# A change to a kernel

A Trainium2 kernel in raw Bass. Each change is traced through the code before it is run; then its result is given, and at the end why.

## The inputs

From the reference program:

~~~python
D_MODEL = 2048
BATCH = 1
SEQ = 512
DEPTH = 2
DEC_BATCH = 8
DEC_SEQ = 8
PAST_LEN = 2048
PAGE_SIZE = 128
N_MIXERS = 2
NORM_EPS = 1e-6
DA_HEAD_DIM = 128
DA_V_DIM = 2 * DA_HEAD_DIM
DA_HEADS = D_MODEL // DA_V_DIM
DA_QK_WIDTH = DA_HEADS * 2 * DA_HEAD_DIM
DA_WIDTH = DA_HEADS * DA_V_DIM
DA_LAYER_INDEX = 1
LAMBDA_INIT = 0.8 - 0.6 * math.exp(-0.3 * (DA_LAYER_INDEX - 1))
Q_BLOCK = 128
RET_HEADS = 8
RET_K_DIM = D_MODEL // RET_HEADS
RET_V_DIM = 2 * RET_K_DIM
RET_QK_WIDTH = RET_HEADS * RET_K_DIM
RET_WIDTH = RET_HEADS * RET_V_DIM
RET_CHUNK = 128
ROPE_BASE = 10000.0
kernel_name = 'hybrid_diffattn_retention_step'
_drawn_inputs = setup_inputs
def setup_inputs(seed: int = 0) -> dict:
    key = jax.random.key(seed)
    ks = jax.random.split(key, 20)
    f = jnp.float32
    n_pages = PAST_LEN // PAGE_SIZE
    n_used = DEC_BATCH * n_pages
    n_phys = n_used + (n_used + 3) // 4
    in_attn = 2 * DA_QK_WIDTH + 2 * DA_WIDTH
    in_ret = 2 * RET_QK_WIDTH + 2 * RET_WIDTH
    def gain(k, n):
        return 1.0 + 0.05 * jax.random.normal(k, (n,), f)
    page_table = jax.random.permutation(ks[5], n_phys)[:n_used].reshape(DEC_BATCH, n_pages).astype(jnp.int32)
    return {
        'x_prompt': jax.random.normal(ks[0], (BATCH, SEQ, D_MODEL), f),
        'x_sample': jax.random.normal(ks[1], (DEC_BATCH, DEC_SEQ, D_MODEL), f),
        'cache_k': jax.random.normal(ks[2], (n_phys, PAGE_SIZE, DA_HEADS, 2 * DA_HEAD_DIM), f),
        'cache_v': jax.random.normal(ks[3], (n_phys, PAGE_SIZE, DA_HEADS, DA_V_DIM), f),
        'page_table': page_table,
        'state_ret': 0.5 * jax.random.normal(ks[4], (DEC_BATCH, RET_HEADS, RET_K_DIM, RET_V_DIM), f),
        'norm_pre_attn': gain(ks[6], D_MODEL),
        'w_in_attn': jax.random.normal(ks[7], (D_MODEL, in_attn), f) * D_MODEL ** -0.5,
        'lambda_q1': 0.1 * jax.random.normal(ks[8], (DA_HEAD_DIM,), f),
        'lambda_k1': 0.1 * jax.random.normal(ks[9], (DA_HEAD_DIM,), f),
        'lambda_q2': 0.1 * jax.random.normal(ks[10], (DA_HEAD_DIM,), f),
        'lambda_k2': 0.1 * jax.random.normal(ks[11], (DA_HEAD_DIM,), f),
        'subln_w_attn': gain(ks[12], DA_V_DIM),
        'w_out_attn': jax.random.normal(ks[13], (DA_WIDTH, D_MODEL), f) * DA_WIDTH ** -0.5,
        'norm_post_attn': gain(ks[14], D_MODEL),
        'norm_pre_ret': gain(ks[15], D_MODEL),
        'w_in_ret': jax.random.normal(ks[16], (D_MODEL, in_ret), f) * D_MODEL ** -0.5,
        'w_out_ret': jax.random.normal(ks[17], (RET_WIDTH, D_MODEL), f) * RET_WIDTH ** -0.5,
        'norm_post_ret': gain(ks[18], D_MODEL),
    }
def setup_inputs(seed=0):
    import zlib
    import numpy as np
    out = dict(_drawn_inputs(seed))
    spreads = {}
    factors = {}
    for name, (base, spread) in spreads.items():
        noise = np.random.default_rng([zlib.crc32(name.encode()), seed]).standard_normal(out[name].shape)
        drawn = base * np.exp(spread * noise) if base else spread * noise
        out[name] = jnp.asarray(drawn.astype(out[name].dtype))
    for name, factor in factors.items():
        out[name] = (out[name] * factor).astype(out[name].dtype)
    return out
~~~

## The kernel

This version passes the check below. Parts that the changes do not touch are left out, as marked.

~~~python
import concourse.bass as bass
from concourse import mybir
from contextlib import ExitStack
import math
import numpy as np
D = 2048
SEQ = 512
NB, NQ = 8, 8
SMP = NB * NQ
T = SEQ + SMP
HALF = T // 2
PAST, PAGE = 2048, 128
# ... lines 13 to 17 left out
KT = D // 128
CH = 4
NCH = KT // CH
TILES = [(t, min(128, T - 128 * t)) for t in range(5)]
MASKED = -1e30
HC = 128 + 128 + 64 + 64 + 8 + 1 + 2
# ... lines 24 to 35 left out
    row = np.arange(SMP)
# ... lines 37 to 49 left out
    rope = np.concatenate([np.cos(ang), np.sin(ang)], 1)
# ... lines 51 to 68 left out
class Stage:
    def __init__(self, kind, /, **a):
        self.kind, self.a, self.upto = kind, a, {}
def adds(s):
# ... lines 73 to 80 stand in the diff
        i = a["i"]
        return {**({"w_used": 1} if i % 8 == 7 else {}), **({"proj0_full": 1} if i == 27 else {})}
    if k == "evacuate":
# ... lines 84 to 97 stand in the diff
        "load_bias_prompt": {"bias_prompt_in": 16}, "load_bias_sample": {"bias_sample_in": 16},
        "load_head": {"head_in": 16},
        "scores": {"full4": 1, "full5": 1, "drained4": 1, "drained5": 1, "max_ready": 1, "exp_ready": 1, "p_ready": 1},
        "p_transpose": {"full7": 1, "drained7": 1},
        "pv": {"full7": 1, "drained7": 1, "o_var": 1, "o_rstd": 1, "o_normed": 1},
# ... lines 103 to 145 left out
def project_step(out, i0, w, cols, coef, kinds, inserts, n0, last, krow=0):
    for i in range(32):
        n = n0 * NCH + i // 8
        if i % 8 == 0 and n == 0:
            for m in (0, 1):
                out.append(Stage("load_w", slot=m, **i0(m)))
            out.append(Stage("split_w", slot=0))
            out.append(Stage("load_w", slot=0, **i0(2)))
        for s in inserts.get(i, []):
            out.append(s)
        out.append(Stage("project", i=i))
        if i % 8 == 2 and not (last and i // 8 == NCH - 1):
            out.append(Stage("split_w", slot=(n + 1) % 2))
            if i0(n + 3) is not None:
                out.append(Stage("load_w", slot=(n + 1) % 2, **i0(n + 3)))
        if i == 28:
            out.append(Stage("evacuate", cb=0, **kinds))
    for s in inserts.get(32, []):
        out.append(s)
    out.append(Stage("evacuate", cb=1, **kinds))
# ... lines 166 to 192 left out
def merge(*ds):
    out = {}
    for d in ds:
        for i, s in d.items():
            out.setdefault(i, []).extend(s)
    return out
def attention_pair(first, project, last=False):
# ... lines 200 to 210 left out
        return dict(w="in0", row=c * CH, cols=(s % 4) * D + (s // 4) * 256, coef=512)
    for s in range(8):
        hh, kind = divmod(s, 4)
        ins = {}
# ... lines 215 to 235 left out
    if project:
        out.append(Stage("carry"))
# ... lines 238 to 256 stand in the diff
    cols = [(0, 256), (D, 256), (2 * D, 512), (2 * D + 256, 512), (4 * D, 512), (4 * D + 256, 512)]
    cols[4], cols[5] = (2 * D + 2 * D, 512), (2 * D + 2 * D + 256, 512)
    def chunk(n):
# ... lines 260 to 262 left out
        return dict(w="in1", row=c * CH, cols=cols[s][0], coef=cols[s][1])
    for s in range(6):
        ins = {}
        if s in (3, 4):
# ... lines 267 to 280 stand in the diff
    for t in range(5):
        out.append(Stage("gate", t=t))
        out.append(Stage("store_ret", t=t))
# ... lines 284 to 293 stand in the diff
        return Segment([Stage("relay_area")] + stages)
# ... lines 295 to 315 left out
def hybrid_step_kernel(nc, x_prompt, x_sample, cache_k, cache_v, page_table, state_ret, norm_pre_attn, w_in_attn,
# ... lines 317 to 321 left out
    MUL, ADD, SUB, MAX = ALU.mult, ALU.add, ALU.subtract, ALU.max
    segs, sem_names = plan()
# ... lines 324 to 326 left out
    gated0_d = nc.dram_tensor("gated_attention", (D, T), f32, kind="Internal").ap()
    gated1_d = nc.dram_tensor("gated_retention", (2 * D, T), f32, kind="Internal").ap()
    x1_d = nc.dram_tensor("x_between_layers", (T, D), f32, kind="Internal").ap()
    weights = {"in0": w_in_attn, "in1": w_in_ret, "out0": w_out_attn, "out1": w_out_ret}
    weights = {k: v.rearrange("(k p) n -> p k n", p=128) for k, v in weights.items()}
    gated = {"out0": gated0_d.rearrange("(k p) t -> p k t", p=128), "out1": gated1_d.rearrange("(k p) t -> p k t", p=128)}
    ck = cache_k.rearrange("n s h d -> n s (h d)")
    cv = cache_v.rearrange("n s h d -> n s (h d)")
    xp, xs = x_prompt.rearrange("b s d -> (b s) d"), x_sample.rearrange("b s d -> (b s) d")
# ... lines 336 to 342 left out
    ctx = ExitStack()
    with ctx:
        def sb(name, shape, dt=f32):
            return ctx.enter_context(nc.sbuf_tensor(name, shape, dt))
        XH, XL = sb("XH", [128, KT, T], f32r), sb("XL", [128, KT, T], f32r)
        WR = sb("WR", [128, 2, CH, 256])
# ... lines 349 to 351 left out
        wpre = sb("wpre", [128, 2, KT])
# ... lines 353 to 359 left out
        used = [0]
        def lay(name, shape, dt=f32):
            n = int(np.prod(shape[1:]))
            lo = used[0]
            used[0] += n
            assert used[0] <= AREA, (name, used[0])
            a = area[0:shape[0], lo:lo + n]
            if dt is not f32:
                a = a.bitcast(dt)
            if len(shape) == 3:
                a = a.rearrange("p (a b) -> p a b", a=shape[1])
            if len(shape) == 4:
                a = a.rearrange("p (a b c) -> p a b c", a=shape[1], b=shape[2])
            return a
# ... lines 374 to 393 left out
        used[0] = 0
        rope, hc = lay("rope_sb", [128, 2 * T]), lay("hc", [128, HC])
# ... lines 396 to 399 left out
        qd, kd, sT = lay("qd", [128, 2, 128]), lay("kd", [128, 256]), lay("sT", [128, 128])
        qz, kz, gt = lay("qz", [128, 2, T]), lay("kz", [SMP, NB, 256]), lay("gt", [128, 2, 4 * 128])
# ... lines 402 to 410 stand in the diff
        wpost_in, wpost_free = ctx.enter_context(nc.semaphore("wpost_in")), ctx.enter_context(nc.semaphore("wpost_free"))
        rows_in = ctx.enter_context(nc.semaphore("rows_in"))
        rope_in = ctx.enter_context(nc.semaphore("rope_in"))
        setup_done = ctx.enter_context(nc.semaphore("setup_done"))
        lam_exp = ctx.enter_context(nc.semaphore("lam_exp"))
        lam_dot = ctx.enter_context(nc.semaphore("lam_dot"))
        starts_done = ctx.enter_context(nc.semaphore("starts_done"))
        sp_passed = ctx.enter_context(nc.semaphore("sp_passed"))
        pe_passed = ctx.enter_context(nc.semaphore("pe_passed"))
        chain_sem = {e: ctx.enter_context(nc.semaphore(f"{e}_order")) for e in ("dve", "act", "pool")}
# ... lines 421 to 434 left out
            def done(self, name):
                v = self.start[name] + self.stage.upto.get(name, 0)
                if name in self.seg.total and self.seg.times > 1:
                    v = self.i * self.seg.total[name] + v
                return v
            def before(self, name):
                return self.done(name) - self.own.get(name, 0)
# ... lines 442 to 454 left out
            def link(self, ins):
                self.n += 1
                ins.then_inc(self.sem, 1)
                v = self.start + self.n
                if self.seg is not None and self.seg.times > 1:
                    v = self.i * self.ROOM + v
                self.eng.wait_ge(self.sem, v)
        def run(eng, cnt, order, do):
            for seg in segs:
                def body(i):
                    cnt.enter(seg, i)
                    if order:
                        order.enter(seg, i)
                    for s in seg.stages:
                        f = do.get(s.kind)
                        if f:
                            cnt.at(s)
                            f(i + seg.first if seg.times > 1 else seg.first, **s.a)
                    if order:
                        order.leave()
                if seg.times > 1:
                    with eng.Fori(0, seg.times) as i:
                        body(i)
                else:
                    body(0)
                cnt.leave()
                if order:
                    order.left()
# ... lines 483 to 490 left out
                eng.nop().then_inc(sem[n], START[n])
# ... lines 492 to 498 stand in the diff
        block = ctx.enter_context(nc.Block())
        @block.sync
        def _(sp):
# ... lines 502 to 507 left out
            with nc.allow_non_contiguous_dma("small vectors, once"):
                for n, w in enumerate((norm_pre_attn, norm_pre_ret)):
                    sp.dma_start(wpre[:, n, :], w.rearrange("(k p) -> p k", p=128)).then_inc(const_in, 16)
                sp.dma_start(subln[:], subln_w_attn.rearrange("(e p) -> p e", p=128)).then_inc(const_in, 16)
            for n, v in enumerate((lambda_q1, lambda_k1, lambda_q2, lambda_k2)):
                sp.dma_start(njunk[:, n * 128:(n + 1) * 128], v.partition_broadcast(128)).then_inc(const_in, 16)
            sp.wait_ge(page_table_in, 16)
            def stand_apart():
                if c.seg.times > 1:
                    sp.sem_inc(sp_passed, 1)
            def load_w(g, slot, w, row, cols, coef):
                sp.wait_ge(sem["w_lo"], c.before("w_lo"))
# ... lines 520 to 532 stand in the diff
                    stand_apart()
                    page = sp.value_load(pt[0:1, b * PAGES + p:b * PAGES + p + 1], min_val=0, max_val=src.shape[0] - 1)
# ... lines 535 to 544 left out
            def row_tables(g):
# ... lines 546 to 560 left out
            def load_rope(g):
                sp.dma_start(rope[:], rope_d).then_inc(rope_in, 16)
            def load_state(g, b):
                for n in ("full6", "drained4", "drained5", "full5"):
                    sp.wait_ge(sem[n], c.before(n))
                    stand_apart()
# ... lines 567 to 590 stand in the diff
            begin(pe, PE_NAMES)
# ... lines 592 to 597 left out
            def tr(out, a, n=128):
                return nc.tensor.matmul(out, a, ident[0:n, 0:n], start=True, stop=True, is_transpose=True, skip_group_check=True)
            def project(g, i):
                chunk, cb, k = i // 8, (i // 4) % 2, i % 4
                slot, kt = chunk % 2, chunk * CH + k
                if i % 8 == 0:
                    pe.wait_ge(sem["w_lo"], c.before("w_lo"))
                if i == 0:
                    pe.wait_ge(sem["x_lo"], c.before("x_lo"))
# ... lines 607 to 679 left out
                pe.wait_ge(sem["e_rows"], c.before("e_rows"))
# ... lines 681 to 755 left out
            def rs_state(g, b):
# ... lines 757 to 764 left out
            def rs_out(g):
                pe.wait_ge(sem["full5"], c.before("full5"))
                pe.nop().then_inc(sem["full6"], 1)
            def gate(g, t):
# ... lines 769 to 772 left out
                pe.sem_inc(pe_passed, 1)
# ... lines 774 to 801 stand in the diff
            def copy(out, in_, scale=1.0):
                return nc.scalar.activation(out, in_, ACT.Copy, scale=scale)
# ... lines 804 to 808 left out
            def split_w(g, slot):
                act.wait_ge(sem[f"w_in{slot}"], c.before(f"w_in{slot}"))
# ... lines 811 to 820 stand in the diff
                act.wait_ge(sem[full], c.before(full))
                if kind == "+":
                    return
                f, extra = ACT.Copy, None
                if kind == "g":
                    act.wait_ge(sem["drained7"], c.before("drained7"))
                    act.wait_ge(sem["carried"], c.before("carried"))
                    dst, f, extra = sg[:, cb, :], ACT.Silu, sgN[:, hh * 2 + cb, :]
                elif kind == "gr":
                    for n in ("drained4", "drained5"):
                        act.wait_ge(sem[n], c.before(n))
                    dst, f = rsg[:, hh * 2 + cb, :], ACT.Silu
                elif kind in ("q", "k"):
# ... lines 834 to 837 left out
                    dst = (qT if kind == "q" else kT)[hh][:, cb, :]
# ... lines 839 to 865 left out
                        ins.then_inc(sem["exp_ready"], 1)
                        act.wait_ge(sem["exp_ready"], c.done("exp_ready"))
# ... lines 868 to 912 left out
                nc.scalar.activation(sN[:], sN[:], ACT.Exp, bias=ebias[:, 4:5], accum_out=lsum[:, 4:5]).then_inc(sem["e_rows"], 1)
                act.wait_ge(sem["e_rows"], c.done("e_rows"))
# ... lines 915 to 937 left out
            def rs_out(g):
# ... lines 939 to 941 left out
            def store_state_p(g):
# ... lines 943 to 945 left out
            def store_state(g, b):
# ... lines 947 to 950 left out
            def store_ret(g, t):
                n, R = 4 + t % 2, TILES[t][1]
# ... lines 953 to 996 stand in the diff
        @block.vector
        def _(dve):
            c, o = Count(), Order(dve, "dve")
            v = nc.vector
            def variance(ss, n):
                return v.tensor_scalar(ss, ss, 1.0 / n, EPS, MUL, ADD)
# ... lines 1003 to 1007 left out
            for n in range(2):
                o.link(v.tensor_tensor_reduce(out=njunk[:, 512:640], in0=njunk[:, n * 256:n * 256 + 128],
                                              in1=njunk[:, n * 256 + 128:n * 256 + 256], scale=1.0, scalar=0.0, op0=MUL, op1=ADD,
                                              accum_out=small[:, n:n + 1]))
# ... lines 1012 to 1015 left out
            v.tensor_scalar(subln[:], subln[:], 1.0 - LAMBDA_INIT, None, MUL).then_inc(setup_done, 1)
            dve.wait_ge(setup_done, 2)
            o.start = o.n
            def row_tables(g):
# ... lines 1020 to 1022 left out
                o.link(v.memset(qrow[:], 0.0))
            def split_w(g, slot):
# ... lines 1025 to 1034 stand in the diff
                    full = "w_used" if cb else "proj0_full"
                    dve.wait_ge(sem[full], c.before(full))
                    dst = yT[:, hh * 2 + cb, :]
                    o.link(v.tensor_tensor(dst[:, 0:HALF], bank[2 * cb][:, 0:HALF], dst[:, 0:HALF], ADD))
                    v.tensor_tensor(dst[:, HALF:T], bank[2 * cb + 1][:, 0:HALF], dst[:, HALF:T], ADD).then_inc(sem[f"proj{cb}_drained"], 1)
# ... lines 1040 to 1056 left out
                dve.wait_ge(sem["exp_ready"], c.done("exp_ready"))
# ... lines 1058 to 1076 left out
                dve.wait_ge(sem["proj0_drained"], c.before("proj0_drained"))
                dve.wait_ge(sem["proj1_drained"], c.before("proj1_drained"))
# ... lines 1079 to 1124 left out
                dve.wait_ge(sem["e_rows"], c.done("e_rows"))
# ... lines 1126 to 1154 left out
            def carry(g):
                for n in ("proj0_drained", "proj1_drained", "drained7", "full6", "full7"):
                    dve.wait_ge(sem[n], c.before(n))
                for hh in range(2):
                    o.link(v.tensor_copy(qS[:, 2 * hh:2 * hh + 2, :], qT[hh][:, :, SEQ:T]))
                    o.link(v.tensor_copy(kS[:, 2 * hh:2 * hh + 2, :], kT[hh][:, :, SEQ:T]))
# ... lines 1161 to 1166 stand in the diff
                dve.wait_ge(rope_in, 16)
                for n in ("full4", "full5"):
                    dve.wait_ge(sem[n], c.before(n))
                dst = (rqT, rkT)[which]
# ... lines 1171 to 1178 left out
            def ret_scores(g, c_):
# ... lines 1180 to 1204 left out
            def ret_norm(g, t):
                R = TILES[t][1]
# ... lines 1207 to 1209 left out
                variance(rst[0:R, 0:1], 512).then_inc(sem["o_var"], 1)
                dve.wait_ge(sem["o_var"], c.done("o_var"))
                dve.wait_ge(sem["o_rstd"], c.done("o_rstd"))
                v.tensor_scalar(oN[0:R, t, :], oN[0:R, t, :], rst[0:R, 1:2], None, MUL).then_inc(sem["o_normed"], 1)
                dve.wait_ge(sem["o_normed"], c.done("o_normed"))
            def rs_scores(g):
                dve.wait_ge(sem["full6"], c.before("full6"))
# ... lines 1217 to 1223 stand in the diff
                                           hc[:, 256:320].rearrange("p (b i) -> p b i", i=8), MUL))
                dve.wait_ge(sem["full5"], c.done("full5"))
# ... lines 1226 to 1233 left out
            def rs_state(g, b):
                dve.wait_ge(sem[f"state_out{b % 2}"], c.before(f"state_out{b % 2}"))
                for e in range(2):
                    dve.wait_ge(sem[f"full{4 + e}"], c.done(f"full{4 + e}"))
                    cols = slice(e * 512, (e + 1) * 512)
                    v.scalar_tensor_tensor(out=Sout[:, b % 2, cols], in0=Sin[:, b % 3, cols], scalar=hc[:, 394:395],
                                           in1=bank[4 + e][:, :], op0=MUL, op1=ADD).then_inc(sem[f"drained{4 + e}"], 1)
                    dve.wait_ge(sem[f"drained{4 + e}"], c.done(f"drained{4 + e}"))
            def gate(g, t):
                n, R = 4 + t % 2, TILES[t][1]
                for m in ("proj0_drained", "proj1_drained", f"gt_out{t % 2}"):
                    dve.wait_ge(sem[m], c.before(m))
                dve.wait_ge(sem[f"full{n}"], c.done(f"full{n}"))
                v.tensor_tensor(gt[:, t % 2, :].rearrange("p (k t) -> p k t", k=4)[:, :, 0:R],
# ... lines 1248 to 1289 stand in the diff
            begin(pool, POOL_NAMES)
# ... lines 1291 to 1294 left out
            def rsqrt(out, a, name, R=128, n=1):
                nc.gpsimd.tensor_tensor(out, a, power[0:R, 0:n], ALU.pow).then_inc(sem[name], 1)
            def pv(g, hp, qb, back):
                pool.wait_ge(sem["o_var"], c.done("o_var"))
                rsqrt(pst[:, 7:8], pst[:, 6:7], "o_rstd")
            def sample_end(g):
                pool.wait_ge(sem["drained7"], c.done("drained7"))
                rsqrt(rsS[:], rsS[:], "s_rstd", n=128)
            def ret_norm(g, t):
# ... lines 1304 to 1318 stand in the diff
_OUTS = [(1, SEQ, D), (NB, NQ, D), (1, SEQ, HEADS, 256), (1, SEQ, HEADS, 256), (1, HEADS, 256, 512),
         (NB, NQ, HEADS, 256), (NB, NQ, HEADS, 256), (NB, HEADS, 256, 512)]
def kernel(**inputs):
# ... lines 1322 to 1327 left out
    for name in _INS:
        a = _np.ascontiguousarray(inputs[name])
        arrays[f"in_{name}"] = a
        args.append(nc.dram_tensor(f"in_{name}", a.shape, _mybir.dt.from_np(a.dtype), kind="ExternalInput").ap())
    for i, shape in enumerate(_OUTS):
        args.append(nc.dram_tensor(f"out_{i}", shape, _mybir.dt.float32, kind="ExternalOutput").ap())
# ... lines 1334 to 1336 left out
~~~

## The check

Each version is built for the chip and then run in the instruction-level simulator with its race detector on. The run must end, and the outputs must be finite and agree with the reference within bounds. A version can fail by a data race, a semaphore race, a deadlock, NaN or inf, wrong values, a read of memory that it has not written, or a refusal by the build. The simulator fills memory that was never written with NaN and refuses most reads of bytes that still belong to an earlier tile.

## Change 1, to the kernel above

~~~diff
--- before.py
+++ after.py
@@ -73,8 +73,10 @@
     k, a = s.kind, s.a
     if k in ("relay_area", "load_rope", "row_tables"):
         return {}
-    if k == "load_w" or k == "load_g":
+    if k == "load_w":
         return {f"w_in{a['slot']}": 16}
+    if k == "load_g":
+        return {"gated_in": 16}
     if k == "split_w" or k == "split_g":
         return {"w_hi": 1, "w_lo": 1}
     if k == "project":
@@ -84,14 +86,11 @@
         return {f"proj{a['cb']}_drained": 1}
     if k == "rope":
         return {"rotated": 1}
-    if k == "norm_tile":
-        st = a["stage"]
-        out = {"x_in": 16}
-        if st:
-            out |= {"y_full": 1, "y_drained": 1, "y_var": 1, "y_rstd": 1, "x_sum": 1}
-        if st < 2:
-            out |= {"x_var": 1, "x_rstd": 1, "x_normed": 1, "xt_full": 1, "x_hi": 1, "x_lo": 1}
-        return out
+    if k == "y_tile":
+        return {"x_in": 16, "y_full": 1, "y_sq": 1, "y_var": 1, "y_rstd": 1, "y_used": 1, "x_sum": 1}
+    if k == "x_tile":
+        return {**({} if a["stage"] else {"x_in": 16}),
+                "x_sq": 1, "x_var": 1, "x_rstd": 1, "x_normed": 1, "xt_full": 1, "x_hi": 4, "x_lo": 1}
     if k == "store_x":
         return {"x_out": 16}
     table = {
@@ -238,19 +237,16 @@
     return out
 def outer_projection(w, krow, add):
     out = []
-    for k in range(2):
-        out.append(Stage("load_g", slot=k, layer=w, row=krow + k))
-    for k in range(KT):
-        out.append(Stage("split_g", slot=k % 2, kt=k))
-        if k + 2 < KT:
-            out.append(Stage("load_g", slot=k % 2, layer=w, row=krow + k + 2))
+    for k in range(0, KT, CH):
+        out.append(Stage("load_g", layer=w, row=krow + k, kt=k))
     def chunk(n):
         if n >= 8 * NCH:
             return None
         s, c = divmod(n, NCH)
         return dict(w=w, row=krow + c * CH, cols=s * 256, coef=0)
     for s in range(8):
-        project_step(out, chunk, w, 0, 0, dict(kind="+" if add else "y", hh=s), {}, s, s == 7)
+        project_step(out, chunk, w, 0, 0, dict(kind="+" if add else "y", hh=s),
+                     {8 * n: [Stage("split_g", kt=n * CH + k) for k in range(CH)] for n in range(NCH)} if s == 0 else {}, s, s == 7)
     return out
 def retention_head():
     out = [Stage("load_head")] + [Stage("load_state", b=b) for b in range(3)]
@@ -267,14 +263,14 @@
             ins = merge(ins, {2 + 2 * j: [Stage("natural", what="r", hh=s - 3, j=j)] for j in range(3)})
         if s == 4:
             for c in range(4):
-                ins = merge(ins, {8 + 6 * c: [Stage("ret_scores", c=c)], 10 + 6 * c: [Stage("ret_out", c=c)],
-                                  12 + 6 * c: [Stage("ret_state", c=c)], min(32, 14 + 6 * c): [Stage("ret_norm", t=c)]})
+                ins = merge(ins, {8 + 6 * c: [Stage("ret_scores", c=c)], 11 + 6 * c: [Stage("ret_out", c=c)],
+                                  12 + 6 * c: [Stage("ret_state", c=c)], 13 + 6 * c: [Stage("ret_norm", t=c)]})
         if s == 5:
-            ins = merge(ins, {0: [Stage("store_state_p"), Stage("rs_scores")], 3: [Stage("rs_intra")]})
+            ins = merge(ins, {0: [Stage("store_state_p"), Stage("rs_scores")], 7: [Stage("rs_intra")]})
             for b in range(NB):
-                ins = merge(ins, {4 + 3 * b: [Stage("rs_state", b=b)],
-                                  6 + 3 * b: [Stage("store_state", b=b)] + ([Stage("load_state", b=b + 3)] if b + 3 < NB else [])})
-            ins = merge(ins, {27: [Stage("rs_out")], 28: [Stage("ret_norm", t=4)]})
+                ins = merge(ins, {8 + 5 * b // 2: [Stage("rs_state", b=b)],
+                                  10 + 5 * b // 2: [Stage("store_state", b=b)] + ([Stage("load_state", b=b + 3)] if b + 3 < NB else [])})
+            ins = merge(ins, {28: [Stage("rs_out")], 29: [Stage("ret_norm", t=4)]})
         project_step(out, chunk, "in1", 0, 0, dict(kind=["q", "k", "v", "v", "g", "g"][s] + "r", hh=s % 2), ins, s, s == 5)
         if s < 2:
             out.append(Stage("rope", which=s))
@@ -284,10 +280,13 @@
     return out
 def norm_segment(stage):
     out = []
-    for t in range(5):
-        out.append(Stage("norm_tile", t=t, stage=stage))
-        if stage:
-            out.append(Stage("store_x", t=t, stage=stage))
+    for t in range(6):
+        if stage and t < 5:
+            out.append(Stage("y_tile", t=t, stage=stage))
+        if stage and t:
+            out.append(Stage("store_x", t=t - 1, stage=stage))
+        if stage < 2 and t:
+            out.append(Stage("x_tile", t=t - 1, stage=stage))
     return out
 def plan():
     def relaid(stages):
@@ -402,9 +401,12 @@
         rjunk, rst = lay("rjunk", [128, 512]), lay("rst", [128, 4])
         used[0] = 0
         yT = lay("yT", [128, KT, T])
-        xt, yn, njunk, wpost = lay("xt", [128, D]), lay("yn", [128, D]), lay("njunk", [128, D]), lay("wpost", [128, D])
-        nst = lay("nst", [128, 8])
-        bank = [ctx.enter_context(nc.psum_tensor(f"bank{i}", [128, 512], f32)) for i in range(8)]
+        gstage = lay("gstage", [128, KT, T])
+        used[0] = KT * T
+        xt, yn, njunk, wpost = lay("xt", [128, 2, D]), lay("yn", [128, 2, D]), lay("njunk", [128, D]), lay("wpost", [128, D])
+        nst = lay("nst", [128, 2, 4])
+        low, high = [ctx.enter_context(nc.psum_tensor(n, [128, 4, 512], f32)) for n in ("low_banks", "high_banks")]
+        bank = [(low, high)[i // 4][:, i % 4, :] for i in range(8)]
         sem = {n: ctx.enter_context(nc.semaphore(n)) for n in sem_names}
         const_in = ctx.enter_context(nc.semaphore("const_in"))
         page_table_in = ctx.enter_context(nc.semaphore("page_table_in"))
@@ -492,7 +494,7 @@
         PE_NAMES = [n for n in sem_names if n.startswith("full") or n in
                     ("w_used", "proj0_full", "y_full", "xt_full", "pv_done")]
         SP_NAMES = [n for n in sem_names if "_in" in n]
-        ACT_NAMES = [n for n in sem_names if "_out" in n] + ["w_hi", "exp_ready", "e_rows", "y_drained", "x_normed", "x_hi",
+        ACT_NAMES = [n for n in sem_names if "_out" in n] + ["w_hi", "exp_ready", "e_rows", "y_sq", "x_sq", "x_normed", "x_hi",
                                                             "proj0_drained", "proj1_drained"]
         POOL_NAMES = ["o_rstd", "s_rstd", "y_rstd", "x_rstd"]
         DVE_NAMES = [n for n in sem_names if n not in PE_NAMES + SP_NAMES + ACT_NAMES + POOL_NAMES]
@@ -520,13 +522,11 @@
                 stand_apart()
                 col = bass.ds(g * coef + cols, 256) if coef else slice(cols, cols + 256)
                 sp.dma_start(WR[:, slot, :, :], weights[w][:, row:row + CH, col]).then_inc(sem[f"w_in{slot}"], 16)
-            def load_g(g, slot, layer, row):
-                sp.wait_ge(sem["w_lo"], c.before("w_lo"))
+            def load_g(g, layer, row, kt):
                 for n in ("gated_out", "gs_out") if layer == "out0" else ("gt_out0", "gt_out1"):
                     sp.wait_ge(sem[n], c.before(n))
-                stand_apart()
-                sp.dma_start(WR[:, slot, :, :].rearrange("p a b -> p (a b)")[:, 0:T], gated[layer][:, row, :]
-                             ).then_inc(sem[f"w_in{slot}"], 16)
+                sp.wait_ge(sem["w_lo"], c.before("w_lo"))
+                sp.dma_start(gstage[:, kt:kt + CH, :], gated[layer][:, row:row + CH, :]).then_inc(sem["gated_in"], 16)
             def load_cache(src, ring, name, freed):
                 def f(g, b, p):
                     sp.wait_ge(sem[freed(p)], c.before(freed(p)))
@@ -567,24 +567,28 @@
                 sp.dma_start(Sin[:, b % 3, :].rearrange("p (e v) -> p e v", e=2),
                              st_in[bass.ds(g + b * HEADS, 1), :, :, :].rearrange("a p e v -> p (a e) v")
                              ).then_inc(sem[f"state_in{b % 3}"], 16)
-            def norm_tile(g, t, stage):
+            def load_x(t, src):
                 R = TILES[t][1]
-                if stage and t == 0:
-                    sp.wait_ge(sem["proj1_drained"], c.before("proj1_drained"))
-                    stand_apart()
+                sp.dma_start(xt[0:R, t % 2, :], src if src is not None else (xp[t * 128:t * 128 + R, :] if t < 4 else xs)
+                             ).then_inc(sem["x_in"], 16)
+            def y_tile(g, t, stage):
+                R = TILES[t][1]
+                if t == 0:
+                    for n in ("proj1_drained", "x_sum", "w_lo"):
+                        sp.wait_ge(sem[n], c.before(n))
                     sp.dma_start(wpost[:], (norm_post_attn, norm_post_ret)[stage - 1].partition_broadcast(128)).then_inc(wpost_in, 16)
-                if stage < 2:
-                    sp.wait_ge(sem["x_hi"], c.before("x_hi"))
-                    sp.wait_ge(sem["x_lo"], c.before("x_lo"))
                 sp.wait_ge(sem["x_out"], c.before("x_out"))
-                if stage == 0:
-                    sp.wait_ge(sem["x_normed"], c.before("x_normed"))
-                src = x1_d[t * 128:t * 128 + R, :] if stage == 2 else (xp[t * 128:t * 128 + R, :] if t < 4 else xs)
-                sp.dma_start(xt[0:R, :], src).then_inc(sem["x_in"], 16)
+                sp.wait_ge(sem["x_normed"], c.before("x_normed"))
+                load_x(t, x1_d[t * 128:t * 128 + R, :] if stage == 2 else None)
+            def x_tile(g, t, stage):
+                if not stage:
+                    if t > 1:
+                        sp.wait_ge(sem["x_normed"], c.before("x_normed") - 1)
+                    load_x(t, None)
             run(sp, c, None, dict(relay_area=all_done(sp, c), load_w=load_w, load_g=load_g, load_k=load_cache(ck, Kr, "k", lambda p: f"full{4 + p % 2}"),
                                   load_v=load_cache(cv, Vr, "v", lambda p: "pv_done"), load_bias_sample=load_bias_sample,
                                   load_bias_prompt=load_bias_prompt, load_head=load_head, load_state=load_state,
-                                  norm_tile=norm_tile, load_rope=load_rope, row_tables=row_tables))
+                                  y_tile=y_tile, x_tile=x_tile, load_rope=load_rope, row_tables=row_tables))
         @block.tensor
         def _(pe):
             c = Count()
@@ -774,28 +778,26 @@
                 for j in range(4):
                     last = tr(bank[n][:, j * 128:j * 128 + R], oN[0:R, t, j * 128:(j + 1) * 128], R)
                 last.then_inc(sem[f"full{n}"], 1)
-            def norm_tile(g, t, stage):
+            def y_tile(g, t, stage):
                 R = TILES[t][1]
-                if stage:
-                    for n in ("proj0_drained", "proj1_drained", "x_lo", "y_drained"):
-                        pe.wait_ge(sem[n], c.before(n))
-                    for j in range(KT):
-                        last = tr(bank[j // 4][0:R, (j % 4) * 128:(j % 4) * 128 + 128], yT[:, j, t * 128:t * 128 + R])
-                    last.then_inc(sem["y_full"], 1)
-                if stage < 2:
-                    pe.wait_ge(sem["x_normed"], c.done("x_normed"))
-                    if stage:
-                        pe.wait_ge(sem["y_drained"], c.done("y_drained"))
-                    pe.wait_ge(sem["x_lo"], c.before("x_lo"))
-                    for j in range(KT):
-                        last = tr(bank[j // 4][:, (j % 4) * 128:(j % 4) * 128 + R], yn[0:R, j * 128:(j + 1) * 128], R)
-                    last.then_inc(sem["xt_full"], 1)
+                for n in ("proj0_drained", "proj1_drained", "y_used"):
+                    pe.wait_ge(sem[n], c.before(n))
+                for j in range(KT):
+                    last = tr(bank[j // 4][0:R, (j % 4) * 128:(j % 4) * 128 + 128], yT[:, j, t * 128:t * 128 + R])
+                last.then_inc(sem["y_full"], 1)
+            def x_tile(g, t, stage):
+                R = TILES[t][1]
+                pe.wait_ge(sem["x_normed"], c.done("x_normed"))
+                pe.wait_ge(sem["x_lo"], c.before("x_lo"))
+                for j in range(KT):
+                    last = tr(bank[4 + j // 4][:, (j % 4) * 128:(j % 4) * 128 + R], yn[0:R, t % 2, j * 128:(j + 1) * 128], R)
+                last.then_inc(sem["xt_full"], 1)
             run(pe, c, None, dict(project=project, scores=scores, p_transpose=p_transpose, pv=pv, o_transpose=o_transpose,
                                   natural=natural, page=page, qk=qk, soft_new=soft_new, e_transpose=e_transpose, mix=mix, value=value, value_new=value_new, sample_end=sample_end,
                                   ret_scores=lambda g, c: ret_scores(g, c),
                                   ret_out=lambda g, c: (ret_out if c else ret_out0)(g, c),
                                   ret_state=lambda g, c: ret_state(g, c), rs_scores=rs_scores, rs_intra=rs_intra,
-                                  rs_state=rs_state, rs_out=rs_out, gate=gate, norm_tile=norm_tile))
+                                  rs_state=rs_state, rs_out=rs_out, gate=gate, y_tile=y_tile, x_tile=x_tile))
         @block.scalar
         def _(act):
             c, o = Count(), Order(act, "act")
@@ -811,10 +813,10 @@
                 act.wait_ge(sem["w_used"], c.before("w_used"))
                 copy(WH[:, slot, :, :], WR[:, slot, :, :]).then_inc(sem["w_hi"], 1)
                 act.wait_ge(sem["w_hi"], c.done("w_hi"))
-            def split_g(g, slot, kt):
-                act.wait_ge(sem[f"w_in{slot}"], c.before(f"w_in{slot}"))
+            def split_g(g, kt):
+                act.wait_ge(sem["gated_in"], c.before("gated_in"))
                 act.wait_ge(sem["w_used"], c.before("w_used"))
-                copy(XH[:, kt, :], WR[:, slot, :, :].rearrange("p a b -> p (a b)")[:, 0:T]).then_inc(sem["w_hi"], 1)
+                copy(XH[:, kt, :], gstage[:, kt, :]).then_inc(sem["w_hi"], 1)
                 act.wait_ge(sem["w_hi"], c.done("w_hi"))
             def evacuate(g, cb, kind, hh):
                 full = "w_used" if cb else "proj0_full"
@@ -953,44 +955,42 @@
                 act.wait_ge(sem[f"drained{n}"], c.before(f"drained{n}"))
                 act.dma_start(gated1_d[bass.ds(g * 512, 512), t * 128:t * 128 + R].rearrange("(k p) t -> p k t", p=128),
                               gt[:, t % 2, :].rearrange("p (k t) -> p k t", k=4)[:, :, 0:R]).then_inc(sem[f"gt_out{t % 2}"], 16)
-            def norm_tile(g, t, stage):
+            def y_tile(g, t, stage):
+                R = TILES[t][1]
+                act.wait_ge(sem["y_full"], c.done("y_full"))
+                nc.scalar.activation(njunk[0:R, :], low[0:R, :, :].rearrange("p a b -> p (a b)"), ACT.Square,
+                                     accum_out=nst[0:R, t % 2, 0:1]).then_inc(sem["y_sq"], 1)
+                act.wait_ge(sem["y_sq"], c.done("y_sq"))
+            def x_tile(g, t, stage):
                 R = TILES[t][1]
                 if stage:
-                    act.wait_ge(sem["y_full"], c.done("y_full"))
-                    act.wait_ge(sem["x_out"], c.before("x_out"))
-                    act.wait_ge(sem["xt_full"], c.before("xt_full"))
-                    for j in range(4):
-                        ins = copy(yn[0:R, j * 512:(j + 1) * 512], bank[j][0:R, :])
-                        if j == 3:
-                            ins.then_inc(sem["y_drained"], 1)
-                            act.wait_ge(sem["y_drained"], c.done("y_drained"))
-                        else:
-                            o.link(ins)
-                if stage < 2:
-                    act.wait_ge(sem["x_rstd"], c.done("x_rstd"))
-                    act.wait_ge(sem["xt_full"], c.before("xt_full"))
-                    copy(yn[0:R, :], xt[0:R, :], scale=nst[0:R, 3:4]).then_inc(sem["x_normed"], 1)
-                    act.wait_ge(sem["x_normed"], c.done("x_normed"))
-                    act.wait_ge(sem["xt_full"], c.done("xt_full"))
-                    for j in range(KT):
-                        ins = copy(XH[:, j, t * 128:t * 128 + R], bank[j // 4][:, (j % 4) * 128:(j % 4) * 128 + R],
-                                   scale=wpre[:, stage, j:j + 1])
-                        if j == KT - 1:
-                            ins.then_inc(sem["x_hi"], 1)
-                            act.wait_ge(sem["x_hi"], c.done("x_hi"))
-                        else:
-                            o.link(ins)
+                    act.wait_ge(sem["x_sum"], c.before("x_sum"))
+                else:
+                    act.wait_ge(sem["x_in"], c.done("x_in"))
+                nc.scalar.activation(njunk[0:R, :], xt[0:R, t % 2, :], ACT.Square, accum_out=nst[0:R, t % 2, 2:3]
+                                     ).then_inc(sem["x_sq"], 1)
+                act.wait_ge(sem["x_rstd"], c.done("x_rstd"))
+                act.wait_ge(sem["xt_full"], c.before("xt_full"))
+                copy(yn[0:R, t % 2, :], xt[0:R, t % 2, :], scale=nst[0:R, t % 2, 3:4]).then_inc(sem["x_normed"], 1)
+                act.wait_ge(sem["x_normed"], c.done("x_normed"))
+                act.wait_ge(sem["xt_full"], c.done("xt_full"))
+                for j in range(KT):
+                    ins = copy(XH[:, j, t * 128:t * 128 + R], bank[4 + j // 4][:, (j % 4) * 128:(j % 4) * 128 + R],
+                               scale=wpre[:, stage, j:j + 1])
+                    if j % 4 == 3:
+                        ins.then_inc(sem["x_hi"], 1)
+                act.wait_ge(sem["x_hi"], c.done("x_hi"))
             def store_x(g, t, stage):
                 R = TILES[t][1]
-                act.wait_ge(sem["x_sum"], c.before("x_sum"))
+                act.wait_ge(sem["x_sum"], c.before("x_sum") - (1 if t < 4 else 0))
                 dst = x1_d[t * 128:t * 128 + R, :] if stage == 1 else (yp[t * 128:t * 128 + R, :] if t < 4 else ys)
-                act.dma_start(dst, xt[0:R, :]).then_inc(sem["x_out"], 16)
+                act.dma_start(dst, xt[0:R, t % 2, :]).then_inc(sem["x_out"], 16)
             run(act, c, o, dict(relay_area=all_done(act, c), split_w=split_w, split_g=split_g, evacuate=evacuate, scores=scores, p_transpose=p_transpose,
                                 natural=natural, store_natural=store_natural, store_gated=store_gated, page=page,
                                 soft_exp=soft_exp, e_transpose=e_transpose, value_new=value_new, store_sample=store_sample,
                                 ret_scores=lambda g, c: ret_scores(g, c), ret_out=lambda g, c: ret_out(g, c),
                                 rs_out=rs_out, store_state_p=store_state_p, store_state=store_state, store_ret=store_ret,
-                                norm_tile=norm_tile, store_x=store_x))
+                                y_tile=y_tile, x_tile=x_tile, store_x=store_x))
             for n in sem_names:
                 if "_out" in n:
                     act.wait_ge(sem[n], c.start[n])
@@ -1025,10 +1025,9 @@
                 dve.wait_ge(sem["w_hi"], c.done("w_hi"))
                 v.tensor_tensor(WL[:, slot, :, :], WR[:, slot, :, :], WH[:, slot, :, :].bitcast(f32), SUB).then_inc(sem["w_lo"], 1)
                 dve.wait_ge(sem["w_lo"], c.done("w_lo"))
-            def split_g(g, slot, kt):
+            def split_g(g, kt):
                 dve.wait_ge(sem["w_hi"], c.done("w_hi"))
-                v.tensor_tensor(XL[:, kt, :], WR[:, slot, :, :].rearrange("p a b -> p (a b)")[:, 0:T],
-                                XH[:, kt, :].bitcast(f32), SUB).then_inc(sem["w_lo"], 1)
+                v.tensor_tensor(XL[:, kt, :], gstage[:, kt, :], XH[:, kt, :].bitcast(f32), SUB).then_inc(sem["w_lo"], 1)
                 dve.wait_ge(sem["w_lo"], c.done("w_lo"))
             def evacuate(g, cb, kind, hh):
                 if kind == "+":
@@ -1161,6 +1160,8 @@
                     o.link(v.tensor_copy(vS[0:SMP, hh * 256:hh * 256 + 256], vn[hh][0:SMP, 4, :]))
                 v.tensor_copy(sgS[:], sgN[:]).then_inc(sem["carried"], 1)
                 dve.wait_ge(sem["carried"], c.done("carried"))
+            def load_rope(g):
+                o.link(v.memset(qz[:], 0.0))
             def rope_(g, which):
                 for n in ("proj0_drained", "proj1_drained"):
                     dve.wait_ge(sem[n], c.before(n))
@@ -1217,7 +1218,6 @@
                 dve.wait_ge(sem["full4"], c.done("full4"))
                 v.tensor_tensor(sT[0:SMP, 0:SMP], bank[4][0:SMP, 0:SMP], hc[0:SMP, 320:384], MUL).then_inc(sem["drained4"], 1)
                 dve.wait_ge(sem["drained4"], c.done("drained4"))
-                o.link(v.memset(qz[:], 0.0))
                 for e in range(2):
                     o.link(v.tensor_tensor(qz[:, e, :].rearrange("p (b r) -> p b r", r=72)[:, :, 0:8],
                                            rqT[:, e, SEQ:T].rearrange("p (b i) -> p b i", i=8),
@@ -1248,42 +1248,36 @@
                                 bank[n][:, :].rearrange("p (k t) -> p k t", k=4)[:, :, 0:R],
                                 rsg[:, :, t * 128:t * 128 + R], MUL).then_inc(sem[f"drained{n}"], 1)
                 dve.wait_ge(sem[f"drained{n}"], c.done(f"drained{n}"))
-            def norm_tile(g, t, stage):
+            def y_tile(g, t, stage):
                 R = TILES[t][1]
-                if stage:
-                    dve.wait_ge(sem["y_drained"], c.done("y_drained"))
-                    o.link(v.tensor_tensor_reduce(out=njunk[0:R, :], in0=yn[0:R, :], in1=yn[0:R, :], scale=1.0, scalar=0.0,
-                                                  op0=MUL, op1=ADD, accum_out=nst[0:R, 0:1]))
-                    variance(nst[0:R, 0:1], D).then_inc(sem["y_var"], 1)
-                    dve.wait_ge(sem["y_var"], c.done("y_var"))
-                    dve.wait_ge(wpost_in, 16 * stage)
-                    dve.wait_ge(sem["y_rstd"], c.done("y_rstd"))
-                    o.link(v.scalar_tensor_tensor(out=yn[0:R, :], in0=yn[0:R, :], scalar=nst[0:R, 1:2], in1=wpost[0:R, :],
-                                                  op0=MUL, op1=MUL))
+                n, xv, yv = nst[0:R, t % 2, :], xt[0:R, t % 2, :], yn[0:R, t % 2, :]
+                dve.wait_ge(sem["y_sq"], c.done("y_sq"))
+                variance(n[:, 0:1], D).then_inc(sem["y_var"], 1)
+                dve.wait_ge(wpost_in, 16 * stage)
+                dve.wait_ge(sem["y_rstd"], c.done("y_rstd"))
+                v.scalar_tensor_tensor(out=yv, in0=low[0:R, :, :].rearrange("p a b -> p (a b)"), scalar=n[:, 1:2],
+                                       in1=wpost[0:R, :], op0=MUL, op1=MUL).then_inc(sem["y_used"], 1)
+                dve.wait_ge(sem["y_used"], c.done("y_used"))
                 dve.wait_ge(sem["x_in"], c.done("x_in"))
-                if stage:
-                    v.tensor_tensor(xt[0:R, :], xt[0:R, :], yn[0:R, :], ADD).then_inc(sem["x_sum"], 1)
-                    dve.wait_ge(sem["x_sum"], c.done("x_sum"))
-                if stage < 2:
-                    o.link(v.tensor_tensor_reduce(out=njunk[0:R, :], in0=xt[0:R, :], in1=xt[0:R, :], scale=1.0, scalar=0.0,
-                                                  op0=MUL, op1=ADD, accum_out=nst[0:R, 2:3]))
-                    variance(nst[0:R, 2:3], D).then_inc(sem["x_var"], 1)
-                    dve.wait_ge(sem["x_var"], c.done("x_var"))
-                    dve.wait_ge(sem["x_hi"], c.done("x_hi"))
-                    for j in range(KT):
-                        xc = slice(t * 128, t * 128 + R)
-                        ins = v.scalar_tensor_tensor(out=XL[:, j, xc], in0=bank[j // 4][:, (j % 4) * 128:(j % 4) * 128 + R],
-                                                     scalar=wpre[:, stage, j:j + 1], in1=XH[:, j, xc].bitcast(f32), op0=MUL, op1=SUB)
-                        if j == KT - 1:
-                            ins.then_inc(sem["x_lo"], 1)
-                            dve.wait_ge(sem["x_lo"], c.done("x_lo"))
-                        else:
-                            o.link(ins)
+                v.tensor_tensor(xv, xv, yv, ADD).then_inc(sem["x_sum"], 1)
+                dve.wait_ge(sem["x_sum"], c.done("x_sum"))
+            def x_tile(g, t, stage):
+                R = TILES[t][1]
+                dve.wait_ge(sem["x_sq"], c.done("x_sq"))
+                variance(nst[0:R, t % 2, 2:3], D).then_inc(sem["x_var"], 1)
+                for j in range(KT):
+                    if j % 4 == 0:
+                        dve.wait_ge(sem["x_hi"], c.done("x_hi") - 3 + j // 4)
+                    xc = slice(t * 128, t * 128 + R)
+                    last = v.scalar_tensor_tensor(out=XL[:, j, xc], in0=bank[4 + j // 4][:, (j % 4) * 128:(j % 4) * 128 + R],
+                                                  scalar=wpre[:, stage, j:j + 1], in1=XH[:, j, xc].bitcast(f32), op0=MUL, op1=SUB)
+                last.then_inc(sem["x_lo"], 1)
+                dve.wait_ge(sem["x_lo"], c.done("x_lo"))
             run(dve, c, o, dict(row_tables=row_tables, relay_area=all_done(dve, c), split_w=split_w, split_g=split_g, evacuate=evacuate, scores=scores, pv=pv, o_transpose=o_transpose,
                                 page=page, place_q=place_q, qk=qk, soft_new=soft_new, soft_exp=soft_exp,
-                                e_transpose=e_transpose, mix=mix, sample_end=sample_end, carry=carry, rope=rope_,
+                                e_transpose=e_transpose, mix=mix, sample_end=sample_end, carry=carry, rope=rope_, load_rope=load_rope,
                                 ret_scores=lambda g, c: ret_scores(g, c), ret_state=lambda g, c: ret_state(g, c),
-                                ret_norm=ret_norm, rs_scores=rs_scores, rs_state=rs_state, gate=gate, norm_tile=norm_tile))
+                                ret_norm=ret_norm, rs_scores=rs_scores, rs_state=rs_state, gate=gate, y_tile=y_tile, x_tile=x_tile))
         @block.gpsimd
         def _(pool):
             c = Count()
@@ -1304,15 +1298,15 @@
                 R = TILES[t][1]
                 pool.wait_ge(sem["o_var"], c.done("o_var"))
                 rsqrt(rst[0:R, 1:2], rst[0:R, 0:1], "o_rstd", R)
-            def norm_tile(g, t, stage):
+            def y_tile(g, t, stage):
                 R = TILES[t][1]
-                if stage:
-                    pool.wait_ge(sem["y_var"], c.done("y_var"))
-                    rsqrt(nst[0:R, 1:2], nst[0:R, 0:1], "y_rstd", R)
-                if stage < 2:
-                    pool.wait_ge(sem["x_var"], c.done("x_var"))
-                    rsqrt(nst[0:R, 3:4], nst[0:R, 2:3], "x_rstd", R)
-            run(pool, c, None, dict(pv=pv, sample_end=sample_end, ret_norm=ret_norm, norm_tile=norm_tile))
+                pool.wait_ge(sem["y_var"], c.done("y_var"))
+                rsqrt(nst[0:R, t % 2, 1:2], nst[0:R, t % 2, 0:1], "y_rstd", R)
+            def x_tile(g, t, stage):
+                R = TILES[t][1]
+                pool.wait_ge(sem["x_var"], c.done("x_var"))
+                rsqrt(nst[0:R, t % 2, 3:4], nst[0:R, t % 2, 2:3], "x_rstd", R)
+            run(pool, c, None, dict(pv=pv, sample_end=sample_end, ret_norm=ret_norm, y_tile=y_tile, x_tile=x_tile))
 _INS = ["x_prompt", "x_sample", "cache_k", "cache_v", "page_table", "state_ret", "norm_pre_attn", "w_in_attn",
         "lambda_q1", "lambda_k1", "lambda_q2", "lambda_k2", "subln_w_attn", "w_out_attn", "norm_post_attn",
         "norm_pre_ret", "w_in_ret", "w_out_ret", "norm_post_ret"]
~~~

### Trace

1. The hunks in order.
 - `adds`: new `gated_in`, `y_sq`, `x_sq`, `y_used`; `x_hi` becomes 4 per tile; `norm_tile` splits into `y_tile` and `x_tile`, both using `x_in`.
 - `outer_projection`: four `load_g` stages of four rows each; `split_g` moves into step 0.
 - `retention_head`: insert positions move.
 - `norm_segment`: six trips, with x one tile behind y.
 - Layout: `gstage`; two-slot `xt`, `yn`, `nst`; `low` and `high` PSUM tensors.
 - Name lists: `y_sq` and `x_sq` go to ACT.
 - SP: new `load_g`, `load_x`, `y_tile`, `x_tile`.
 - PE: y transposes use banks 0-3, x transposes banks 4-7.
 - ACT: `split_g`, squares, `x_hi`, `store_x`.
 - DVE: `split_g`, a `qz` memset in `load_rope`, `y_tile`, `x_tile`.
 - Pool: rsqrt on `nst[:, t % 2]`.

2. Layout. `yT` takes words 0..9215 (16*576) and `gstage` 9216..18431. After the reset `xt` is 9216..13311, `yn` 13312..17407, `njunk` 17408..19455, `wpost` 19456..21503, `nst` up to 21511. The definition of `AREA` is left out, so its assert cannot be tested here. `xt`, `yn` and part of `njunk` share words with `gstage`.

3. Can the norm overwrite `gstage` too early? SP at `t == 0` waits for `proj1_drained`, `x_sum`, `w_lo`, so every DVE `split_g` read is done before `load_x`. ACT writes `njunk` after `y_full`, which PE raises only after both `proj*_drained`. Closed by those waits.

4. `gated_in`: the four loads add 64. Each `split_g` waits `c.before("gated_in")`, and all four loads precede the first split in the stage list, so the wait is for all 64. No partial count is used. The second retention half reloads `gstage` after `w_lo` covers every previous split. Clean.

5. Does PE read XH or XL before the split? Inserts at 0, 8, 16, 24 come before `project` of that i, and PE waits `w_lo` at `i % 8 == 0`. At i=8 the splits write kt 4..7 while chunk 0 read kt 0..3; the ACT wait on `w_used` covers older readers. Ordered.

6. PSUM in the norm. PE fills banks 0-3 after `y_used` of the previous tile; ACT reads `low` after `y_full`; DVE reads it after `y_rstd`, which follows `y_var` and `y_sq`. For banks 4-7 PE waits the previous `x_lo`. ACT copies four columns of one bank, increments, and moves to the next bank while DVE reads the finished one: `c.done("x_hi") - 3 + j // 4` gives 1, 2, 3, 4 above the start for tile 0. The Trainium skill says ScalarE is strict FIFO, so the k-th increment marks bank 4+k-1 finished. No shared bank at one time.

7. `yn` and `nst` slots. DVE `y_tile(t)` writes `yn` slot t%2 after its own `x_tile(t-2)`, which waited `x_hi`, hence `xt_full`, hence the PE read. ACT rewrites `yn` slot t%2 in stage 1 after `x_sum`. Pool's rsqrt follows the variance. These close.

8. Deadlock check for stage 1, t=2: SP needs `x_normed` of tile 0 and `x_out` of tile 0. Both precede y_tile 2 in the stage order. ACT `x_tile(1)` waits `x_sum` of tile 2, which needs `y_sq` of tile 2, already issued by ACT. The last trip, t=5, has only `store_x(4)` and `x_tile(4)`. `store_x(4)` subtracts 0, since no later sum precedes it. No cycle.

9. `x_in` in stage 0. SP runs `x_tile` for tiles 0 and 1. The only wait is under `if t > 1:`, so load 0 and load 1 are issued back to back, each `.then_inc(sem["x_in"], 16)`. ACT for tile 0 does `act.wait_ge(sem["x_in"], c.done("x_in"))`, i.e. 16 above the start. With both in flight, can increments of load 1 meet it? The Trainium skill's DMA page says each of up to 16 engines posts +1 separately, and that two DMAs in flight sharing a semaphore can pass a wait for the first before it has landed; being on one queue does not order completion. Eight from load 0 and eight from load 1 make 16. Nothing printed stands between them: the removed version waited `x_normed` before each stage 0 load.

10. Middle trip, tile 2: SP waits `x_normed - 1`, value 1 above the start, so load 0 is consumed, but load 1 may be in flight while load 2 goes out. ACT waits 32 above the start for tile 1; 16 from load 0 plus a mixture of loads 1 and 2 reach it. Tile 4 behaves the same against tile 3.

11. Stage 1 and 2. At `y_tile` t=1 `x_out` before is zero further stores and `x_normed` zero further tiles, so loads 0 and 1 again overlap, while DVE waits `x_in` for tile 0. The same ambiguity follows. In addition `x_out`: store t-1 can be issued after `x_sum` of t-1 while store t-2 is in flight, since ACT has no wait on `x_out`; SP's wait for store t-2 before loading over slot t%2 can be met by store t-1's increments.

12. The kernel's other double-buffered streams use a semaphore per slot (`w_in{slot}`, `state_in{b % 3}`, `gt_out{t % 2}`); `x_in` and `x_out` have two slots and one name.

13. `qz` memset: it now runs once at `load_rope`. `rs_scores` writes the same strided 8-column blocks on every head and no printed line writes others, so zeros between them persist. Placement of `load_rope` relative to `relay_area` is in left-out lines. The new insert positions, such as state b=7 at 25 and 27, stay ahead of `rs_out` at 28, and `ret_norm` c=3 lands at 31. Orders are kept.

14. Ranking: buffers, banks and stage order hold up. The two-deep loads on one `x_in` occur in the very first segment, with nothing between them on any schedule, and the intermediate wait of 16 can be satisfied by either DMA. The forecast is a semaphore race reported on `x_in` first. The data race that follows from it, and the `x_out` ambiguity, come behind. The remaining doubt is whether the detector treats two DMAs of one queue as ordered.

Verdict before the run: it fails with a semaphore race (chance of passing: 14 in 100).

### Result

The version failed with a semaphore race.

~~~text
SemaphoreRace: Activation (I-24890) waits for semaphore $161 x_in >= 32, which can be met by SP (I-86) (incremented it to 32) and also by SP (I-87) (incremented it to 48): on hardware the wait may pass after either.
~~~

## Trying a fix

Step 9 found it: Activation's wait for `x_in` at 32 belongs to tile 0, I-86 is its load, and I-87, tile 1's, raises the count to 48. A repair can count each slot's loads apart; the `x_out` slip of step 11 gets the same cure.

~~~diff
--- before.py
+++ after.py
@@ -88,10 +88,10 @@
         return {"rotated": 1}
     if k == "y_tile":
-        return {"x_in": 16, "y_full": 1, "y_sq": 1, "y_var": 1, "y_rstd": 1, "y_used": 1, "x_sum": 1}
+        return {f"x_in{a['t'] % 2}": 16, "y_full": 1, "y_sq": 1, "y_var": 1, "y_rstd": 1, "y_used": 1, "x_sum": 1}
     if k == "x_tile":
-        return {**({} if a["stage"] else {"x_in": 16}),
+        return {**({} if a["stage"] else {f"x_in{a['t'] % 2}": 16}),
                 "x_sq": 1, "x_var": 1, "x_rstd": 1, "x_normed": 1, "xt_full": 1, "x_hi": 4, "x_lo": 1}
     if k == "store_x":
-        return {"x_out": 16}
+        return {f"x_out{a['t'] % 2}": 16}
     table = {
         "load_bias_prompt": {"bias_prompt_in": 16}, "load_bias_sample": {"bias_sample_in": 16},
@@ -571,5 +571,5 @@
                 R = TILES[t][1]
                 sp.dma_start(xt[0:R, t % 2, :], src if src is not None else (xp[t * 128:t * 128 + R, :] if t < 4 else xs)
-                             ).then_inc(sem["x_in"], 16)
+                             ).then_inc(sem[f"x_in{t % 2}"], 16)
             def y_tile(g, t, stage):
                 R = TILES[t][1]
@@ -578,5 +578,5 @@
                         sp.wait_ge(sem[n], c.before(n))
                     sp.dma_start(wpost[:], (norm_post_attn, norm_post_ret)[stage - 1].partition_broadcast(128)).then_inc(wpost_in, 16)
-                sp.wait_ge(sem["x_out"], c.before("x_out"))
+                sp.wait_ge(sem[f"x_out{t % 2}"], c.before(f"x_out{t % 2}"))
                 sp.wait_ge(sem["x_normed"], c.before("x_normed"))
                 load_x(t, x1_d[t * 128:t * 128 + R, :] if stage == 2 else None)
@@ -967,5 +967,5 @@
                     act.wait_ge(sem["x_sum"], c.before("x_sum"))
                 else:
-                    act.wait_ge(sem["x_in"], c.done("x_in"))
+                    act.wait_ge(sem[f"x_in{t % 2}"], c.done(f"x_in{t % 2}"))
                 nc.scalar.activation(njunk[0:R, :], xt[0:R, t % 2, :], ACT.Square, accum_out=nst[0:R, t % 2, 2:3]
                                      ).then_inc(sem["x_sq"], 1)
@@ -985,5 +985,5 @@
                 act.wait_ge(sem["x_sum"], c.before("x_sum") - (1 if t < 4 else 0))
                 dst = x1_d[t * 128:t * 128 + R, :] if stage == 1 else (yp[t * 128:t * 128 + R, :] if t < 4 else ys)
-                act.dma_start(dst, xt[0:R, t % 2, :]).then_inc(sem["x_out"], 16)
+                act.dma_start(dst, xt[0:R, t % 2, :]).then_inc(sem[f"x_out{t % 2}"], 16)
             run(act, c, o, dict(relay_area=all_done(act, c), split_w=split_w, split_g=split_g, evacuate=evacuate, scores=scores, p_transpose=p_transpose,
                                 natural=natural, store_natural=store_natural, store_gated=store_gated, page=page,
@@ -1259,5 +1259,5 @@
                                        in1=wpost[0:R, :], op0=MUL, op1=MUL).then_inc(sem["y_used"], 1)
                 dve.wait_ge(sem["y_used"], c.done("y_used"))
-                dve.wait_ge(sem["x_in"], c.done("x_in"))
+                dve.wait_ge(sem[f"x_in{t % 2}"], c.done(f"x_in{t % 2}"))
                 v.tensor_tensor(xv, xv, yv, ADD).then_inc(sem["x_sum"], 1)
                 dve.wait_ge(sem["x_sum"], c.done("x_sum"))
~~~

A slot's next load follows `x_normed` or the slot's store, so it comes after the wait for the load before it. A slot's next store follows that load, which waited for the previous store. The stage 2 load of tile t still waits for the stage 1 store of tile t. Two semaphores more are needed, and the names likely come from `adds`. The larger risk is a second fault in this broad change that the first one hid. Chance of passing: 77 in 100.

The patched version passed the check.

The pass confirms that per-slot counts remove the race; the patched version was not run on a chip. It cures the fault and keeps both loads in flight. "belongs to tile 0" rests on `START`, which is left out: from 0 the wait would be tile 1's. "the names likely come from `adds`" also guesses at left-out lines. The failing run did not report `x_out`, so that hunk is not proven alone.

## Why change 1 failed

For two loads on one semaphore, as here, an uncounted increment is safe only when ordered after the wait or after the increments that the wait counted. By the Trainium skill's DMA page a load's engines post separately, so two loads in flight can mix. Before the change, SP waited for `c.before("x_normed")` ahead of each stage 0 load. A chip is exposed too: ACT could square an `xt` slot before it has fully landed (not run).

The trace in hindsight. Step 9 decided it, and step 10 carries it to the middle loads. Which of the two the message shows depends on the starting count, which is not printed: step 10's pair if it is 0, step 9's if it is 16. Step 12 miscounts `state_in{b % 3}`, a three-slot ring, among the double-buffered streams.

Step 11 names a second fault, the shared `x_out`. The failing run does not report it; the patched version no longer has it, as `x_out{t % 2}` separates the stores.

The doubt in step 14 is settled: the checker does not take two SP loads as ordered for a wait. Step 14's "very first segment" rests on `plan`, whose order of segments is left out; steps 2 and 13 leave `AREA` and the place of `load_rope` open.

To carry over. When a DMA buffer grows from one slot to several, look between two successive loads or stores for a wait that covers the completion of the earlier one; if none stands there, a wait for an intermediate count on their shared completion semaphore can be met by either. A semaphore per slot cures this if a slot's next transfer comes after the wait for its last one; so does such a wait between the transfers, or one wait for the total of all of them, as for `gated_in` in step 4.
